# A change to a kernel

A Trainium2 kernel in Tile for eight cores. Each change is traced through the code before it is run; then its result is given, and at the end why.

## The inputs

From the reference program:

~~~python
D_MODEL = 1024
BATCH = 1
SEQ = 1024
DEPTH = 2
GROUP_WIDTH = D_MODEL // 2
D_MIX = 3 * GROUP_WIDTH
BLOCK = 128
RMS_EPS = 1e-6
NEG_INF = -1e30
MLA_HEADS = 8
MLA_NOPE_DIM = 64
MLA_ROPE_DIM = 32
MLA_QK_DIM = MLA_NOPE_DIM + MLA_ROPE_DIM
MLA_V_DIM = 64
MLA_Q_LORA = 256
MLA_KV_LORA = 128
ROPE_THETA = 10000.0
CONV_DIM = GROUP_WIDTH
CONV_WIDTH = 3
SWA_HEADS = 8
SWA_KV_HEADS = 2
SWA_GROUP = SWA_HEADS // SWA_KV_HEADS
SWA_HEAD_DIM = 64
SWA_WINDOW = 128
IN_SPLITS = (
    MLA_Q_LORA, MLA_KV_LORA, MLA_ROPE_DIM, GROUP_WIDTH,
    CONV_DIM, CONV_DIM, CONV_DIM, GROUP_WIDTH,
    SWA_HEADS * SWA_HEAD_DIM, SWA_KV_HEADS * SWA_HEAD_DIM,
    SWA_KV_HEADS * SWA_HEAD_DIM, GROUP_WIDTH,
)
IN_COLS = sum(IN_SPLITS)
kernel_name = "hymba_mla_shortconv_swa_hybrid"
_drawn_inputs = setup_float32
def setup_float32(seed: int = 0) -> dict:
    key = jax.random.key(0)
    ks = jax.random.split(key, 14)
    f32 = jnp.float32
    def nrm(k, shape, scale):
        return jax.random.normal(k, shape, f32) * scale
    def gain(k, n):
        return 1.0 + 0.02 * jax.random.normal(k, (DEPTH, n), f32)
    return {
        "x": jax.random.normal(ks[0], (BATCH, SEQ, D_MODEL), f32),
        "norm_g": gain(ks[1], D_MODEL),
        "w_in": nrm(ks[2], (DEPTH, D_MODEL, IN_COLS), D_MODEL ** -0.5),
        "mla_q_a_norm": gain(ks[3], MLA_Q_LORA),
        "mla_w_qb": nrm(ks[4], (DEPTH, MLA_Q_LORA, MLA_HEADS * MLA_QK_DIM), MLA_Q_LORA ** -0.5),
        "mla_kv_a_norm": gain(ks[5], MLA_KV_LORA),
        "mla_w_kvb": nrm(ks[6], (DEPTH, MLA_KV_LORA, MLA_HEADS * (MLA_NOPE_DIM + MLA_V_DIM)), MLA_KV_LORA ** -0.5),
        "mla_q_norm": gain(ks[7], MLA_QK_DIM),
        "mla_k_norm": gain(ks[8], MLA_QK_DIM),
        "conv_w": nrm(ks[9], (DEPTH, CONV_WIDTH, CONV_DIM), CONV_WIDTH ** -0.5),
        "swa_q_norm": gain(ks[10], SWA_HEAD_DIM),
        "swa_k_norm": gain(ks[11], SWA_HEAD_DIM),
        "swa_sinks": nrm(ks[12], (DEPTH, SWA_HEADS), 0.5),
        "w_out": nrm(ks[13], (DEPTH, D_MIX, D_MODEL), D_MIX ** -0.5),
    }
def setup_float32(seed=0):
    import zlib
    import numpy as np
    out = dict(_drawn_inputs(seed))
    spreads = {}
    factors = {'norm_g': 2.693,
     'mla_q_a_norm': 8.0,
     'mla_kv_a_norm': 8.0,
     'mla_q_norm': 8.0,
     'mla_k_norm': 8.0,
     'swa_q_norm': 8.0,
     'swa_k_norm': 8.0,
     'swa_sinks': 200.0}
    for name, (base, spread) in spreads.items():
        noise = np.random.default_rng([zlib.crc32(name.encode()), seed]).standard_normal(out[name].shape)
        drawn = base * np.exp(spread * noise) if base else spread * noise
        out[name] = __import__('jax').numpy.asarray(drawn.astype(out[name].dtype))
    for name, factor in factors.items():
        out[name] = (out[name] * factor).astype(out[name].dtype)
    return out
def setup_inputs():
    return {k: jnp.asarray(v).astype(jnp.bfloat16) for k, v in setup_float32(0).items()}
~~~

## The kernel

This version passes the check below. Parts that the changes do not touch are left out, as marked.

~~~python
import numpy as np
import ml_dtypes
import concourse.bass as bass
import concourse.tile as tile
from concourse import mybir
from concourse.libnrt import PhysicalAddress, get_dma_mask_from_physical, logical_to_physical_core_id
from concourse.kernels.custom_comms.operand import DstId, remote_transfer
A = mybir.AluOpType
F = mybir.ActivationFunctionType
BF = mybir.dt.bfloat16
H = mybir.dt.float16
F32 = mybir.dt.float32
X = mybir.AxisListType.X
POOL = mybir.EngineType.Pool
GROUPS = [list(range(8))]
EPS = 1e-6
# ... lines 17 to 20 left out
def _tables():
# ... lines 22 to 26 left out
    blk = np.zeros((128, 128), np.float32)
# ... lines 28 to 45 left out
    flag = np.repeat((np.arange(8) >= 2).astype(np.float32), 128)[:, None]
    t["rope"] = np.concatenate([co, co, -si, si, flag], axis=1).astype(np.float32)
# ... lines 48 to 50 left out
def kernel(tc, ins, outs):
# ... lines 52 to 59 left out
    vpid = nc.vector.partition_id()
    from contextlib import ExitStack
    with ExitStack() as es:
        cp = es.enter_context(tc.sbuf_pool(name="const", bufs=1))
        wp = es.enter_context(tc.sbuf_pool(name="w", bufs=1))
        ap_ = es.enter_context(tc.sbuf_pool(name="act", bufs=1))
        sp = es.enter_context(tc.sbuf_pool(name="small", bufs=2))
# ... lines 67 to 73 stand in the diff
        nc.scalar.dma_start(out=gx[:, 0, :], in_=ins["norm_g"][0:1, :].to_broadcast([128, 1024]))
        S_ = K()
        S_.ga = cp.tile([128, 6], BF, name="ga")
        nc.scalar.dma_start(out=S_.ga[:, 0:4], in_=ins["mla_q_a_norm"].rearrange("l (c p) -> p (l c)", p=128))
        nc.scalar.dma_start(out=S_.ga[:, 4:6], in_=ins["mla_kv_a_norm"].rearrange("l p -> p l"))
        c128 = cp.tile([128, 4, 128], BF, name="c128")
        nc.scalar.dma_start(out=c128[:].rearrange("p a b -> p (a b)"), in_=D["c128"][:, :])
        ident, blk, maskq, maskt = (c128[:, i, :] for i in range(4))
        maskw = cp.tile([128, 512], BF, name="maskw")
        nc.vector.memset(maskw[:, 0:384], 0.0)
        nc.vector.tensor_copy(out=maskw[:, 384:512], in_=maskq)
        ident16 = cp.tile([128, 128], H, name="ident16")
        nc.vector.tensor_copy(out=ident16[:], in_=ident)
        epst = cp.tile([128, 1], F32, name="epst")
        nc.vector.memset(epst[:], EPS)
        onec = cp.tile([128, 1], BF, name="onec")
        nc.vector.memset(onec[:], 1.0)
        rope = cp.tile([128, 65], F32, name="rope")
        flag = rope[:, 64:65]
        bias = [cp.tile([128, 4, 256], BF, name=f"bias{b}") for b in range(2)]
        W = [K(), K()]
        prev_dma = []
        def wload(out, in_, eng=None):
            d = (eng or nc.sync).dma_start(out=out, in_=in_)
            if len(prev_dma) >= 4:
                tc.add_manual_dep(d.ins, prev_dma[-4].ins.name,
                                  mybir.DependencyInfo(mybir.DependencyClass.Sync, mybir.DependencyReason.DATA),
                                  reason="pace")
            prev_dma.append(d)
            return d
        def load_weights(l, part):
            w = W[l]
            win = w_in[l].rearrange("(k p) n -> p k n", p=128)
            if part == 0:
                w.lat = wp.tile([128, 8, 416], BF, name=f"wlat{l}")
                w.qb = wp.tile([128, 2, 768], BF, name=f"wqb{l}")
# ... lines 110 to 114 left out
            elif part == 1:
                w.sq = wp.tile([128, 8, 256], BF, name=f"wsq{l}", tag="wsq")
                w.skv = wp.tile([128, 8, 2, 64], BF, name=f"wskv{l}", tag="wskv")
# ... lines 118 to 224 left out
        def prep_diag(l):
            w = W[l]
            w.dg = cp.tile([128, 2, 3, 128], H, name=f"dg{l}")
            for m in range(2):
                for j in range(3):
                    nc.gpsimd.tensor_scalar(out=w.dg[:, m, j, :], in0=ident16[:], scalar1=w.cwf[:, m, j:j + 1],
                                            scalar2=None, op0=A.mult)
# ... lines 232 to 244 left out
        def rsqrt(out_, in_, scale, bias_ap):
            t = sp.tile(list(in_.shape), F32, name="rs_t", tag=f"rs{in_.shape[-1]}")
            nc.scalar.activation(out=t[:], in_=in_, func=F.Ln, bias=bias_ap, scale=scale)
            nc.scalar.activation(out=out_, in_=t[:], func=F.Exp, scale=-0.5)
        def arms():
            for arm in tc.SwitchCoreId([POOL], n=512):
                me = arm.logical % 8
# ... lines 252 to 260 left out
        def pair_send(name, dst, dst_slot, src_of):
            with tc.collective(replica_groups=GROUPS, shared_outs=[dst[:]], sems=1, stream="pair",
                               alternate_barrier_sems=True) as cc:
                for me, target, arm in arms():
                    tr = []
                    for d in range(2):
# ... lines 267 to 269 left out
                        tr.append(remote_transfer(dst_ids=[DstId(rid=pa.rid, pnc=pa.pnc)], dma_engine_mask=mask,
                                                  remote_sem=cc.sems[0].sem, src=src_of(d), dst=dst_slot(me & 1)))
                    cc.remote_dma_fused(tr)
                cc.wait_inc(cc.sems[0], 16, acquire=[dst[:]], expected_ns=2500)
        def one_send(dst, src, to, stream, wide=False):
            with tc.collective(replica_groups=GROUPS, shared_outs=[dst[:]], sems=1, stream=stream,
                               alternate_barrier_sems=True) as cc:
                for me, target, arm in arms():
                    pa, mask = target(to(me))
                    assert not wide or mask.bit_count() == 16
                    cc.remote_dma_fused([remote_transfer(
                        dst_ids=[DstId(rid=pa.rid, pnc=pa.pnc)], dma_engine_mask=mask if wide else low8(mask),
                        remote_sem=cc.sems[0].sem, src=src[:], dst=dst[:])])
                cc.wait_inc(cc.sems[0], 16 if wide else 8, acquire=[dst[:]], expected_ns=2500)
        def chip(dst, src, **pat):
            with tc.collective(replica_groups=GROUPS, shared_outs=[dst[:]], sems=1, stream="chip",
                               alternate_barrier_sems=True) as cc:
                n = cc.remote_dma_broadcast_einops(dst[:], src[:], remote_sem=cc.sems[0], **pat)
                cc.wait_inc(cc.sems[0], n, acquire=[dst[:]])
        qkv_s = ap_.tile([128, 8, 258], H, name="qkv_s")
        nc.vector.memset(qkv_s[:, :, 256:258], 1.0)
        kTm = ap_.tile([128, 1024], H, name="kTm")
        nc.vector.memset(kTm[96:97, :], 1.0)
        tpar = nc.tensor.partition_id() % 2
        E_ = mybir.EngineType
        es.enter_context(tc.manual_schedule(engines={E_.PE, E_.Activation, E_.DVE, E_.Pool}))
        def gate_a(ps, shape):
            xc = ap_.tile(shape, H, name="gxc", tag="gxc", bufs=3)
            nc.vector.tensor_scalar(out=xc[:], in0=ps, scalar1=-40.0, scalar2=None, op0=A.max)
            return xc
        def gate_b(xc, shape):
            t = ap_.tile(shape, F32, name="gt", tag="gt", bufs=1)
            nc.scalar.activation(out=t[:], in_=xc[:], func=F.Exp, scale=-1.0)
            nc.scalar.activation(out=t[:], in_=t[:], func=F.Ln, bias=1.0)
            s = ap_.tile(shape, H, name="gs16", tag="gs16", bufs=2)
            nc.scalar.activation(out=s[:], in_=t[:], func=F.Exp, scale=-1.0)
            return s
        def gate_c(xc, s, shape, name):
            g = ap_.tile(shape, H, name=name, tag=name)
            nc.vector.tensor_tensor(out=g[:], in0=xc[:], in1=s[:], op=A.mult)
            return g
        warm = cp.tile([128, 512], H, name="warm")
        nc.vector.memset(warm[:], 0.0)
        def heat(n):
            pw = psF([128, 512])
            for _ in range(n):
                nc.tensor.matmul(pw[:], lhsT=warm[:, 0:128], rhs=warm[:], start=True, stop=True)
        heat(8)
        x_cur = x_bf
        for l in range(2):
            w = W[l]
            ss = sp.tile([128, 3], F32, name="ss")
            if l == 0:
# ... lines 323 to 336 stand in the diff
            hown = ap_.tile([128, 8, 128], H, name="hown", tag="hown")
            for n in range(2):
                pt = psF([128, 4, 128], H)
                for k in range(4):
                    nc.tensor.transpose(pt[:, k, :], hr[n][:, k * 128:(k + 1) * 128], ident16[:])
                if n == 0:
                    nc.vector.tensor_copy(out=hown[:, 0:4], in_=pt[:])
                else:
                    nc.scalar.copy(out=hown[:, 4:8], in_=pt[:])
            h2 = ap_.tile([128, 2, 8, 128], H, name="h2", tag="h2")
            pair_send("h", h2, lambda s: h2[:, s], lambda d: hown[:])
# ... lines 348 to 350 left out
            else:
                xg = wp.tile([128, 8, 1024], BF, name="xg", tag="wo", bufs=2)
            pl = psF([128, 3, 128])
            pm = psF([128, 64])
# ... lines 355 to 363 left out
            lsq = ap_.tile([128, 3, 128], BF, name="lsq", tag="lsq")
            nc.scalar.activation(out=lsq[:], in_=pl[:], func=F.Square)
            lat = ap_.tile([128, 3, 128], H, name="lat", tag="lat")
            for m in (2, 0, 1):
                nc.vector.tensor_scalar(out=lat[:, m, :], in0=pl[:, m, :], scalar1=w.glf[:, m:m + 1], scalar2=None,
                                        op0=A.mult)
            def gm_mm(a, b):
# ... lines 371 to 377 stand in the diff
            nc.tensor.matmul(pm[:, 33:34], lhsT=lsq[:, 2, :], rhs=onec[:], start=True, stop=True)
            nc.tensor.matmul(pm[:, 32:33], lhsT=lsq[:, 0, :], rhs=onec[:], start=True, stop=False)
            nc.tensor.matmul(pm[:, 32:33], lhsT=lsq[:, 1, :], rhs=onec[:], start=False, stop=True)
            pkvs = [psF([128, 4, 128]) for n in range(2)]
            for n in range(2):
                nc.tensor.matmul(pkvs[n][:], lhsT=lat[:, 2, :], rhs=w.kvb[:, n * 512:(n + 1) * 512],
                                 start=True, stop=True)
            pqs = []
            for n in range(2):
                pq = psF([128, 4, 96])
                for m in range(2):
                    nc.tensor.matmul(pq[:], lhsT=lat[:, m, :], rhs=w.qb[:, m, n * 384:(n + 1) * 384],
                                     start=(m == 0), stop=(m == 1))
                pqs.append(pq)
            if l == 1:
                gm_mm(3, 8)
            else:
                heat(5)
            mkr = sp.tile([128, 34], F32, name="mkr")
            nc.vector.tensor_copy(out=mkr[:], in_=pm[:, 0:34])
            eq = sp.tile([128, 1], F32, name="eq")
            nc.vector.tensor_scalar(out=eq[:], in0=mkr[:, 32:33], scalar1=EPS / 256, scalar2=EPS * EPS, op0=A.mult,
                                    op1=A.add)
            rkv = sp.tile([128, 1], F32, name="rkv")
            rsqrt(rkv[:], mkr[:, 33:34], 1.0 / 128, epst[:])
# ... lines 403 to 411 left out
            for n in range(2):
                nc.scalar.activation(out=qkv_s[:, 4 * n:4 * n + 4, 192:256], in_=pkvs[n][:, :, 64:128], func=F.Copy,
                                     scale=rkv[:])
# ... lines 415 to 436 left out
            rsqrt(rk[:], st[:, 8:16], 1.0 / 96, ek[:])
            qrope(1)
            nc.vector.tensor_reduce(out=st[:, 0:8], in_=sqq[:], axis=X, op=A.add)
            rq = sp.tile([128, 8], F32, name="rq")
            rsqrt(rq[:], st[:, 0:8], 1.0 / 96, eq[:])
            rkk = sp.tile([128, 8], F32, name="rkk")
            nc.vector.tensor_scalar(out=rkk[:], in0=rk[:], scalar1=rkv[:], scalar2=None, op0=A.mult)
            for n in range(2):
                hs = slice(4 * n, 4 * n + 4)
                nc.vector.tensor_tensor(out=qkv_s[:, hs, 96:160], in0=pkvs[n][:, :, 0:64],
                                        in1=rkk[:, hs].unsqueeze(2).to_broadcast([128, 4, 64]), op=A.mult)
            nc.vector.tensor_tensor(out=qkv_s[:, :, 160:192], in0=kt[:].unsqueeze(1).to_broadcast([128, 8, 32]),
                                    in1=rk[:].unsqueeze(2).to_broadcast([128, 8, 32]), op=A.mult)
            nc.vector.tensor_tensor(out=q1[:], in0=q1[:], in1=q2[:], op=A.add)
            for n in range(2):
                hs = slice(4 * n, 4 * n + 4)
                nc.vector.tensor_tensor(out=qkv_s[:, hs, 0:64], in0=pqs[n][:, :, 0:64],
                                        in1=rq[:, hs].unsqueeze(2).to_broadcast([128, 4, 64]), op=A.mult)
            nc.vector.tensor_tensor(out=qkv_s[:, :, 64:96], in0=q1[:],
                                    in1=rq[:].unsqueeze(2).to_broadcast([128, 8, 32]), op=A.mult)
            qkv = ap_.tile([128, 8, 258], H, name="qkv", tag="qkv")
            chip(qkv, qkv_s, rearrange="R p S f -> S p R f")
            def proj_mm(pc, wt, ms=(0, 1)):
                for m in ms:
                    for k in range(8):
# ... lines 462 to 481 stand in the diff
                                                   in1=bias[b][:, hh, :], scale=-1.0, scalar=w.nsink[:, hh:hh + 1],
                                                   op0=A.add, op1=A.min, accum_out=nms[:, hh:hh + 1])
                tmp = sp.tile([128, 4], F32, name="tmps")
                nc.vector.tensor_tensor(out=tmp[:], in0=nms[:], in1=w.nsink, op=A.subtract)
                SW[b] = (sb, nms, tmp)
            def swaexp(b):
                sb, nms, tmp = SW[b]
                ls = sp.tile([128, 4], F32, name="ls")
                p = ap_.tile([128, 4, 256], H, name="pswa", tag="pswa")
                for hh in range(4):
                    nc.scalar.activation(out=p[:, hh, :], in_=sb[:, hh, :], func=F.Exp, scale=-1.0,
                                         bias=nms[:, hh:hh + 1], accum_out=ls[:, hh:hh + 1])
                es_ = sp.tile([128, 4], F32, name="es_")
                nc.scalar.activation(out=es_[:], in_=tmp[:], func=F.Exp)
                SW[b] = (p, ls, es_)
# ... lines 497 to 508 stand in the diff
                pTs_ = ap_.tile([128, 8, 128], H, name="pTs_", tag="pTs_")
                for g in range(2):
                    pt = psF([128, 4, 128])
                    for i in range(4 * g, 4 * g + 4):
                        nc.tensor.matmul(pt[:, i % 4, :], lhsT=p[:, i // 2, (i % 2) * 128:(i % 2) * 128 + 128],
                                         rhs=dl[:, i // 2, :], start=True, stop=True)
                    if g == 0:
                        nc.vector.tensor_copy(out=pTs_[:, 0:4], in_=pt[:])
                    else:
                        nc.scalar.copy(out=pTs_[:, 4:8], in_=pt[:])
                SW[b] = pTs_
            def swa3(b):
                pTs_ = SW[b]
                po = psF([128, 2, 128])
                for hi in range(2):
                    for m in range(2):
                        for kb in range(2):
                            nc.tensor.matmul(po[64 * hi:64 * hi + 64, m, :], lhsT=vS[:, b + kb, :],
                                             rhs=pTs_[:, 2 * (2 * hi + m) + kb, :], start=(kb == 0), stop=(kb == 1))
                SW[b] = po
            def swa4(b):
                po = SW[b]
                nc.vector.tensor_tensor(out=yos[:, b], in0=po[:], in1=gsw[:, :, b * 128:(b + 1) * 128],
# ... lines 532 to 567 stand in the diff
            rsqrt(rsq_[:].rearrange("p a b -> p (a b)"), pmq[:].rearrange("p a b -> p (a b)"), 1.0, epst[:])
# ... lines 569 to 574 stand in the diff
            ptq = psF([128, 1024], H)
            ptk = psF([128, 1024], H)
            def tr(dst, c0, b0):
                for b in range(b0, b0 + 4):
                    nc.tensor.transpose(dst[0:96, b * 128:(b + 1) * 128], qkv[:, b, c0:c0 + 96], ident16[:])
            def ev(dst, src, hf, g):
                cs = slice(hf * 512, (hf + 1) * 512)
# ... lines 582 to 633 stand in the diff
                    nc.tensor.matmul(pn[0:1, i * 128:(i + 1) * 128], lhsT=nms_[t][:, i:i + 1], rhs=ident16[:],
                                     start=True, stop=True)
                nc.scalar.copy(out=qT[96:97, t * 256:(t + 1) * 256], in_=pn[0:1, 0:256])
            pTs = {}
            def sexp(t):
                for jp in range(t + 1):
                    ps = psF([128, 512])
                    last = jp == t
                    for u in range(2):
                        j = 2 * jp + u
                        kk_ = kTm[0:97, j * 128:(j + 1) * 128]
                        if not last:
                            nc.tensor.matmul(ps[:, u * 256:u * 256 + 256], lhsT=kk_, rhs=qT[0:97, t * 256:t * 256 + 256],
                                             start=True, stop=True)
                        else:
                            q0 = j * 128
                            nc.tensor.matmul(ps[:, u * 256:u * 256 + 128], lhsT=ident, rhs=maskt, start=True,
                                             stop=False)
                            nc.tensor.matmul(ps[:, u * 256:u * 256 + 128], lhsT=kk_, rhs=qT[0:97, q0:q0 + 128],
                                             start=False, stop=True)
                            if u == 0:
                                nc.tensor.matmul(ps[:, 128:256], lhsT=kk_, rhs=qT[0:97, q0 + 128:q0 + 256],
                                                 start=True, stop=True)
                    n = 384 if last else 512
                    pT = ap_.tile([128, 512], H, name="pT", tag="pT", bufs=8)
                    nc.scalar.activation(out=pT[:, 0:n], in_=ps[:, 0:n], func=F.Exp)
                    pTs[t, jp] = pT
            def pv_mm(t):
                po = psF([128, 2, 66])
                for i in range(2):
                    qb = 2 * t + i
                    for j in range(qb + 1):
                        c0 = 256 if j == 2 * t + 1 else (j % 2) * 256 + i * 128
                        nc.tensor.matmul(po[:, i, :], lhsT=pTs[t, j // 2][:, c0:c0 + 128], rhs=qkv[:, j, 192:258],
                                         start=(j == 0), stop=(j == qb))
                rl = sp.tile([128, 2, 1], F32, name="rl")
# ... lines 670 to 717 stand in the diff
            py = psF([128, 2, 256])
            for m in range(2):
# ... lines 720 to 777 stand in the diff
                        for me, target, arm in arms():
                            pa, mask = target(0)
                            cc.remote_dma_fused([remote_transfer(
                                dst_ids=[DstId(rid=pa.rid, pnc=pa.pnc)], dma_engine_mask=mask,
                                remote_sem=cc.sems[n].sem, src=x_new[:, a:b], dst=xg[:, me, a:b])])
                            if me == 0:
                                tot = 0
# ... lines 785 to 788 left out
                with tc.If(pid == 0):
                    for a, b in cuts:
                        nc.sync.dma_start(out=out[:, a:b].rearrange("(r p) d -> p r d", p=128), in_=xg[:, :, a:b])
            x_cur = x_new
~~~

## The check

Each version is built for the chip and then run in the instruction-level simulator with its race detector on. The run must end, and the outputs must be finite and agree with the reference within bounds. A version can fail by a data race, a semaphore race, a deadlock, NaN or inf, wrong values, a read of memory that it has not written, or a refusal by the build. The simulator fills memory that was never written with NaN and refuses most reads of bytes that still belong to an earlier tile. Tile gives a tile its slot at its first write; tiles of one tag take their slots in the order in which the code first writes them, while other ready work may be reordered; a deadlock over slots is found when the kernel is built.

## Change 1, to the kernel above

~~~diff
--- before.py
+++ after.py
@@ -67,7 +67,9 @@
         pp = es.enter_context(tc.psum_pool(name="ps", bufs=1))
         nc.scalar.preload_act_table_set("natural_log_exp_and_others")
         def psF(shape, dt=F32):
-            return pp.tile(shape, dt, name="psF", tag="F", bufs=8)
+            return pp.tile(shape, dt, name="psF", tag="F", bufs=6)
+        def psG(shape, dt=F32):
+            return pp.tile(shape, dt, name="psG", tag="G", bufs=2)
         x_bf = ap_.tile([128, 1024], BF, name="x_bf")
         nc.sync.dma_start(out=x_bf[:], in_=x_in)
         gx = cp.tile([128, 2, 1024], BF, name="gx")
@@ -323,14 +325,14 @@
                 xgf = ap_.tile([128, 1024], F32, name="xgf", tag="xgf")
             for i, (a, b) in enumerate(((0, 512), (512, 768), (768, 1024))):
                 junk = ap_.tile([128, 512], BF, name="junk", tag="junk")
-                nc.scalar.activation(out=junk[:, 0:b - a], in_=x_cur[:, a:b], func=F.Square, accum_out=ss[:, i:i + 1])
-            for n in range(2):
-                sl = slice(n * 512, (n + 1) * 512)
-                nc.vector.tensor_tensor(out=xgf[:, sl], in0=x_cur[:, sl], in1=gx[:, l, sl], op=A.mult)
+                nc.scalar.activation(out=junk[:, 0:b - a], in_=x_cur[:, a:b], func=F.Square, scale=1.0 / 32,
+                                     accum_out=ss[:, i:i + 1])
             sst = sp.tile([128, 1], F32, name="sst")
-            nc.vector.tensor_reduce(out=sst[:], in_=ss[:], axis=X, op=A.add)
+            nc.vector.tensor_scalar(out=sst[:], in0=ss[:, 0:1], scalar1=ss[:, 1:2], scalar2=EPS, op0=A.add, op1=A.add)
+            for a, b in ((0, 512), (512, 768), (768, 1024))[l:]:
+                nc.vector.tensor_tensor(out=xgf[:, a:b], in0=x_cur[:, a:b], in1=gx[:, l, a:b], op=A.mult)
             r = sp.tile([128, 1], F32, name="r")
-            rsqrt(r[:], sst[:], 1.0 / 1024, epst[:])
+            rsqrt(r[:], ss[:, 2:3], 1.0, sst[:])
             hr = [ap_.tile([128, 512], H, name=f"hr{n}", tag=f"hr{n}") for n in range(2)]
             nc.vector.tensor_scalar(out=hr[0][:], in0=xgf[:, 0:512], scalar1=r[:], scalar2=None, op0=A.mult)
             nc.scalar.activation(out=hr[1][:], in_=xgf[:, 512:1024], func=F.Copy, scale=r[:])
@@ -371,7 +373,7 @@
                 for k in range(a, b):
                     nc.tensor.matmul(pg[:], lhsT=hown[:, k, :], rhs=w.gm[:, k, :], start=(k == 0), stop=(k == 7))
             if l == 1:
-                pg = psF([128, 512])
+                pg = psG([128, 512])
                 gm_mm(0, 3)
             else:
                 heat(2)
@@ -462,20 +464,23 @@
                         nc.tensor.matmul(pc[:, m], lhsT=wt[:, k, m * 128:(m + 1) * 128], rhs=h2[:, :, k, :],
                                          start=(k == 0), stop=(k == 7))
             def ptile():
-                return psF([128, 2, 2, 128])
+                return psG([128, 2, 2, 128])
             def fl(pc):
                 return pc[:].rearrange("p m b c -> p m (b c)")
             yoc = ap_.tile([128, 2, 2, 128], BF, name="yoc", tag="yoc")
             yos = ap_.tile([128, 2, 2, 128], H, name="yos", tag="yos")
             SW = {}
-            def swa1(b):
-                nms = sp.tile([128, 4], F32, name="nms")
+            def swa1_pe(b):
                 pss = [psF([128, 2, 256]) for i in range(2)]
                 for m in range(2):
                     for i in range(2):
                         lo = 64 * i
                         nc.tensor.matmul(pss[i][:, m, :], lhsT=qT2[lo:lo + 64, m, b, :],
                                          rhs=kT[lo:lo + 64, b * 128:b * 128 + 256], start=True, stop=True)
+                SW[b] = pss
+            def swa1_dv(b):
+                pss = SW[b]
+                nms = sp.tile([128, 4], F32, name="nms")
                 sb = ap_.tile([128, 4, 256], F32, name="sb", tag="sb")
                 for hh in (0, 2, 1, 3):
                     nc.vector.tensor_tensor_reduce(out=sb[:, hh, :], in0=pss[hh // 2][:, hh % 2, :],
@@ -497,12 +502,12 @@
             def swa1b(b):
                 p, ls, es_ = SW[b]
                 nc.vector.tensor_tensor(out=ls[:], in0=ls[:], in1=es_[:], op=A.add)
-                rls = sp.tile([128, 4], F32, name="rls")
-                nc.vector.reciprocal(out=rls[:], in_=ls[:])
+                rls = sp.tile([128, 4], H, name="rls")
+                with nc.allow_low_precision(reason="scales an fp16 identity"):
+                    nc.vector.reciprocal(out=rls[:], in_=ls[:])
                 dl = ap_.tile([128, 4, 128], H, name="dl", tag="dl")
-                for s in range(4):
-                    nc.vector.tensor_scalar(out=dl[:, s, :], in0=ident16[:], scalar1=rls[:, s:s + 1], scalar2=None,
-                                            op0=A.mult)
+                nc.vector.tensor_tensor(out=dl[:], in0=ident16[:].unsqueeze(1).to_broadcast([128, 4, 128]),
+                                        in1=rls[:].unsqueeze(2).to_broadcast([128, 4, 128]), op=A.mult)
                 SW[b] = (p, dl)
             def swa2(b):
                 p, dl = SW[b]
@@ -532,36 +537,38 @@
                                         op=A.mult)
             if l == 0:
                 prep_small2()
-            pk = psF([128, 512])
-            for k in range(8):
-                nc.tensor.matmul(pk[0:64, 0:256].rearrange("p (a b) -> p a b", a=2), lhsT=w.skv[:, k, 0, :],
-                                 rhs=h2[:, :, k, :], start=(k == 0), stop=(k == 7))
-            ssk = ap_.tile([64, 256], BF, name="ssk", tag="ssk")
-            nc.scalar.activation(out=ssk[:], in_=pk[0:64, 0:256], func=F.Square)
-            pv = psF([128, 2, 64])
+            pkv = psF([128, 2, 2, 64])
             for b in range(2):
                 for k in range(8):
-                    nc.tensor.matmul(pv[:, b, :], lhsT=h2[:, b, k, :], rhs=w.skv[:, k, 1, :], start=(k == 0),
-                                     stop=(k == 7))
-            nc.tensor.matmul(pk[0:64, 256:512], lhsT=blk[0:64, 0:64], rhs=ssk[:], start=True, stop=True)
-            ha = ap_.tile([128, 196], H, name="ha", tag="ha")
+                    nc.tensor.matmul(pkv[:, b], lhsT=h2[:, b, k, :], rhs=w.skv[:, k], start=(k == 0), stop=(k == 7))
+            ssk = sp.tile([128, 2], F32, name="ssk")
+            for b in range(2):
+                jk = ap_.tile([128, 64], BF, name="jk", tag="jk")
+                nc.scalar.activation(out=jk[:], in_=pkv[:, b, 0, :], func=F.Square, scale=0.125,
+                                     accum_out=ssk[:, b:b + 1])
             vS = ap_.tile([128, 3, 64], H, name="vS", tag="vS")
-            nc.scalar.copy(out=vS[:, 1:3, :], in_=pv[:])
-            nc.scalar.copy(out=ha[:, 128:192], in_=pv[:, 1, :])
-            rsk = ap_.tile([64, 256], F32, name="rsk", tag="rsk")
-            rsqrt(rsk[:], pk[0:64, 256:512], 1.0, epst[0:64, :])
-            kT = ap_.tile([128, 384], H, name="kT", tag="kT")
-            for hf in range(2):
-                nc.vector.tensor_tensor(out=kT[64 * hf:64 * hf + 64, 128:384], in0=pk[0:64, 0:256], in1=rsk[:],
-                                        op=A.mult)
-            nc.vector.tensor_copy(out=ha[:, 0:128], in_=kT[:, 256:384])
+            nc.scalar.copy(out=vS[:, 1:3, :], in_=pkv[:, :, 1, :])
+            rsk = sp.tile([128, 2], F32, name="rsk")
+            rsqrt(rsk[:], ssk[:], 1.0, epst[:])
+            krow = ap_.tile([128, 2, 2, 64], H, name="krow", tag="krow")
+            for b in range(2):
+                nc.vector.tensor_scalar(out=krow[:, b], in0=pkv[:, b, 0:1, :].to_broadcast([128, 2, 64]),
+                                        scalar1=rsk[:, b:b + 1], scalar2=None, op0=A.mult)
             psq = ptile()
             proj_mm(psq, w.sq)
             ssq = ap_.tile([128, 2, 256], BF, name="ssq", tag="ssq")
             nc.scalar.activation(out=ssq[:], in_=fl(psq), func=F.Square)
+            ptkk = psF([128, 2, 128], H)
+            for b in range(2):
+                nc.tensor.transpose(ptkk[:, b, :], krow[:, b].rearrange("p a b -> p (a b)"), ident16[:])
+            kT = ap_.tile([128, 384], H, name="kT", tag="kT")
+            nc.vector.tensor_copy(out=kT[:, 128:384], in_=ptkk[:].rearrange("p a b -> p (a b)"))
+            ha = ap_.tile([128, 196], H, name="ha", tag="ha")
+            nc.gpsimd.tensor_copy(out=ha[:, 128:192], in_=vS[:, 2, :])
+            nc.gpsimd.tensor_copy(out=ha[:, 0:128], in_=kT[:, 256:384])
             U = ap_.tile([128, 2, 260], H, name="U", tag="U")
             pc2 = ptile()
-            proj_mm(pc2, w.c[:, :, 2, :])
+            proj_mm(pc2, w.c[:, :, 2, :], (0,))
             pmq = psF([128, 2, 256])
             nc.tensor.matmul(pmq[:], lhsT=blk, rhs=ssq[:], start=True, stop=True)
             rsq_ = ap_.tile([128, 2, 256], F32, name="rsq_", tag="rsq_")
@@ -569,6 +576,7 @@
             qT2 = ap_.tile([128, 2, 2, 128], H, name="qT2", tag="qT2")
             nc.vector.scalar_tensor_tensor(out=qT2[:].rearrange("p a b c -> p a (b c)"), in0=fl(psq), scalar=w.gsw,
                                            in1=rsq_[:], op0=A.mult, op1=A.mult)
+            proj_mm(pc2, w.c[:, :, 2, :], (1,))
             csb = ap_.tile([128, 2, 256], H, name="csb", tag="csb")
             nc.scalar.copy(out=csb[:], in_=fl(pc2))
             qT = ap_.tile([128, 1024], H, name="qT", tag="qT")
@@ -582,52 +590,41 @@
                 if g == "q":
                     nc.vector.tensor_scalar(out=dst[0:96, cs], in0=src[0:96, cs], scalar1=w.gcol, scalar2=None,
                                             op0=A.mult)
-                elif hf:
-                    nc.vector.tensor_copy(out=dst[0:96, cs], in_=src[0:96, cs])
                 else:
                     nc.scalar.copy(out=dst[0:96, cs], in_=src[0:96, cs])
-            tr(ptk, 96, 0)
-            tr(ptk, 96, 4)
-            tr(ptq, 0, 4)
-            tr(ptq, 0, 0)
-            ev(kTm, ptk, 0, "k")
-            ev(kTm, ptk, 1, "k")
-            ev(qT, ptq, 1, "q")
-            ev(qT, ptq, 0, "q")
-            pc0 = ptile()
-            proj_mm(pc0, w.c[:, :, 0, :])
-            nc.vector.tensor_tensor(out=U[:, :, 2:258], in0=fl(pc0), in1=csb[:], op=A.mult)
-            nc.vector.tensor_copy(out=ha[:, 192:196].rearrange("p (a b) -> p a b", a=2), in_=U[:, :, 256:258])
-            hl = ap_.tile([128, 196], H, name="hl", tag="hl")
-            one_send(hl, ha, lambda me: (me + 2) % 8, "pair")
-            prep_diag(l)
-            if l == 1:
-                gmx = gate_a(pg[:], [128, 512])
             o_s = ap_.tile([128, 8, 64], H, name="o_s", tag="o_s")
             nms_ = {}
-            def smax(t):
+            def smax_pe(t):
                 two = t >= 2
-                nm = sp.tile([128, 2], F32, name="nm", bufs=4)
-                nm2 = sp.tile([128, 2], F32, name="nm2") if two else None
-                for i in range(2):
-                    qb = 2 * t + i
-                    d0 = qb * 128
-                    for kh in range(1 + two):
+                pss = {}
+                for kh in range(1 + two):
+                    for i in range(2):
+                        d0 = (2 * t + i) * 128
                         a = kh * 512
                         n = min(d0 + 128, a + 512) - a
-                        ps = psF([128, 512])
-                        nc.tensor.matmul(ps[:, 0:n], lhsT=qT[0:96, d0:d0 + 128], rhs=kTm[0:96, a:a + n],
+                        pss[kh, i] = psF([128, 512])
+                        nc.tensor.matmul(pss[kh, i][:, 0:n], lhsT=qT[0:96, d0:d0 + 128], rhs=kTm[0:96, a:a + n],
                                          start=True, stop=True)
+                nms_[t] = pss
+            def smax_dv(t):
+                two = t >= 2
+                pss = nms_[t]
+                nm = sp.tile([128, 2], H, name="nm", bufs=4)
+                nm2 = sp.tile([128, 2], F32, name="nm2") if two else None
+                for kh in range(1 + two):
+                    for i in range(2):
+                        n = min((2 * t + i) * 128 + 128, kh * 512 + 512) - kh * 512
+                        ps = pss[kh, i]
                         if kh < two:
                             nc.vector.tensor_reduce(out=nm2[:, i:i + 1], in_=ps[:, 0:n], axis=X, op=A.max, negate=True)
                         else:
                             sj = ap_.tile([128, 512], BF, name="sj", tag="sj")
-                            nc.vector.tensor_tensor_reduce(
-                                out=sj[:, 0:n], in0=ps[:, 0:n], in1=maskw[:, 512 - n:512], scale=-1.0,
-                                scalar=nm2[:, i:i + 1] if two else 3e38, op0=A.add, op1=A.min, accum_out=nm[:, i:i + 1])
-                nmh = sp.tile([128, 2], H, name="nmh", bufs=4)
-                nc.vector.tensor_copy(out=nmh[:], in_=nm[:])
-                nms_[t] = nmh
+                            with nc.allow_low_precision(reason="a maximum, rounded once"):
+                                nc.vector.tensor_tensor_reduce(
+                                    out=sj[:, 0:n], in0=ps[:, 0:n], in1=maskw[:, 512 - n:512], scale=-1.0,
+                                    scalar=nm2[:, i:i + 1] if two else 65504.0, op0=A.add, op1=A.min,
+                                    accum_out=nm[:, i:i + 1])
+                nms_[t] = nm
             def aug(t):
                 pn = psF([128, 512])
                 for i in range(2):
@@ -670,48 +667,70 @@
                 nc.vector.reciprocal(out=rl[:], in_=po[:, :, 64:65])
                 nc.vector.tensor_tensor(out=o_s[:, 2 * t:2 * t + 2, :], in0=po[:, :, 0:64],
                                         in1=rl[:].to_broadcast([128, 2, 64]), op=A.mult)
+            for h_ in range(2):
+                tr(ptk, 96, 4 * h_)
+            for h_ in (1, 0):
+                tr(ptq, 0, 4 * h_)
+            ev(kTm, ptk, 0, "k")
+            ev(kTm, ptk, 1, "k")
+            ev(qT, ptq, 1, "q")
+            ev(qT, ptq, 0, "q")
+            swa1_pe(1)
+            pc0 = ptile()
+            proj_mm(pc0, w.c[:, :, 0, :], (0,))
+            swa1_dv(1)
+            smax_pe(3)
+            proj_mm(pc0, w.c[:, :, 0, :], (1,))
+            smax_dv(3)
+            swaexp(1)
+            nc.vector.tensor_tensor(out=U[:, :, 2:258], in0=fl(pc0), in1=csb[:], op=A.mult)
+            nc.gpsimd.tensor_copy(out=ha[:, 192:196].rearrange("p (a b) -> p a b", a=2), in_=U[:, :, 256:258])
+            hl = ap_.tile([128, 196], H, name="hl", tag="hl")
+            one_send(hl, ha, lambda me: (me + 2) % 8, "pair")
+            prep_diag(l)
+            smax_pe(2)
+            pc3 = ptile()
+            proj_mm(pc3, w.c[:, :, 3, :], (0,))
+            aug(3)
+            smax_dv(2)
+            swa1b(1)
+            sexp(3)
+            smax_pe(1)
+            proj_mm(pc3, w.c[:, :, 3, :], (1,))
+            smax_dv(1)
+            aug(2)
+            sexp(2)
+            cgx = gate_a(fl(pc3), [128, 2, 256])
+            smax_pe(0)
+            swa2(1)
+            smax_dv(0)
+            pv_mm(3)
+            aug(1)
+            nc.gpsimd.tensor_copy(out=kT[:, 0:128], in_=hl[:, 0:128])
+            nc.gpsimd.tensor_copy(out=vS[:, 0, :], in_=hl[:, 128:192])
+            nc.gpsimd.tensor_scalar(out=U[:, :, 0:2], in0=hl[:, 192:196].rearrange("p (a b) -> p a b", a=2),
+                                    scalar1=flag, scalar2=None, op0=A.mult)
             psg = ptile()
-            pc3 = ptile()
-            smax(3)
-            swa1(1)
-            smax(2)
-            aug(3)
-            proj_mm(pc3, w.c[:, :, 3, :], (0,))
-            sexp(3)
-            smax(1)
-            aug(2)
-            proj_mm(pc3, w.c[:, :, 3, :], (1,))
-            swaexp(1)
-            sexp(2)
-            swa1b(1)
-            cgx = gate_a(fl(pc3), [128, 2, 256])
-            smax(0)
-            aug(1)
             proj_mm(psg, w.sg, (0,))
-            pv_mm(3)
             sexp(1)
-            swa2(1)
-            nc.vector.tensor_copy(out=kT[:, 0:128], in_=hl[:, 0:128])
-            nc.vector.tensor_copy(out=vS[:, 0, :], in_=hl[:, 128:192])
-            nc.vector.tensor_scalar(out=U[:, :, 0:2], in0=hl[:, 192:196].rearrange("p (a b) -> p a b", a=2),
-                                    scalar1=flag, scalar2=None, op0=A.mult)
-            swa1(0)
             aug(0)
+            swa1_pe(0)
+            pv_mm(2)
+            swa1_dv(0)
+            sexp(0)
             proj_mm(psg, w.sg, (1,))
-            pv_mm(2)
-            sexp(0)
-            swaexp(0)
             cgs = gate_b(cgx, [128, 2, 256])
             pv_mm(1)
-            swa3(1)
-            sgx = gate_a(fl(psg), [128, 2, 256])
+            swaexp(0)
             pv_mm(0)
             o_r = ap_.tile([128, 8, 64], H, name="o_r", tag="o_r")
             chip(o_r, o_s, rearrange="R p S f -> S p R f")
-            swa1b(0)
+            swa3(1)
+            sgx = gate_a(fl(psg), [128, 2, 256])
+            sgc = gate_c(cgx, cgs, [128, 2, 256], "sgc")
             pc1 = ptile()
             proj_mm(pc1, w.c[:, :, 1, :])
-            sgc = gate_c(cgx, cgs, [128, 2, 256], "sgc")
+            swa1b(0)
             sgs = gate_b(sgx, [128, 2, 256])
             gb = ap_.tile([128, 2, 256], H, name="gb", tag="gb")
             nc.vector.tensor_tensor(out=gb[:], in0=fl(pc1), in1=sgc[:], op=A.mult)
@@ -720,58 +739,65 @@
                 for j in range(3):
                     nc.tensor.matmul(py[:, m, :], lhsT=w.dg[:, m, j, :], rhs=U[:, m, j:j + 256], start=(j == 0),
                                      stop=(j == 2))
-            if l == 0:
-                pg = psF([128, 512])
-                gm_mm(0, 8)
-                gmx = gate_a(pg[:], [128, 512])
             swa2(0)
             for m in range(2):
                 nc.vector.tensor_tensor(out=yoc[:, :, m, :], in0=py[:, m, :].rearrange("p (b c) -> p b c", b=2),
                                         in1=gb[:, m, :].rearrange("p (b c) -> p b c", b=2), op=A.mult)
+            if l == 0:
+                pg = psG([128, 512])
+                gm_mm(0, 8)
+                gmx = gate_a(pg[:], [128, 512])
             gsw = gate_c(sgx, sgs, [128, 2, 256], "gswa")
             swa4(1)
+            prt = ap_.tile([128, 1024], H, name="prt", tag="prt")
+            oth = ap_.tile([128, 1024], H, name="oth", tag="oth")
+            pps = [psG([128, 512]) for n in range(2)]
+            def g_mm(ps, who, cols, cs, last):
+                for c in cs:
+                    nc.tensor.matmul(ps, lhsT=(yoc, yos)[c // 2][:, bass.ds(who, 1), c % 2, :].rearrange("p a b -> p (a b)"),
+                                     rhs=w.o[:, c, cols], start=(c == 0), stop=(c == last))
+            for n in range(2):
+                g_mm(pps[n][:], 1 - tpar, slice(n * 512, (n + 1) * 512), (0, 1), 3)
             swa3(0)
+            cuts = ((0, 512), (512, 768), (768, 1024)) if l == 0 else ((0, 256), (256, 640), (640, 1024))
+            pos = [psF([128, 512]) for _ in cuts]
+            g_mm(pos[0][:, 0:cuts[0][1]], tpar, slice(0, cuts[0][1]), (0, 1), 9)
             swa4(0)
+            for n in range(2):
+                g_mm(pps[n][:], 1 - tpar, slice(n * 512, (n + 1) * 512), (2, 3), 3)
+            nc.scalar.copy(out=oth[:, 0:512], in_=pps[0][:])
+            nc.vector.tensor_copy(out=oth[:, 512:1024], in_=pps[1][:])
             gms = gate_b(gmx, [128, 512])
             gm = gate_c(gmx, gms, [128, 512], "gm")
             ym = ap_.tile([128, 512], H, name="ym", tag="ym")
             nc.vector.tensor_tensor(out=ym[:], in0=o_r[:].rearrange("p a b -> p (a b)"), in1=gm[:], op=A.mult)
-            prt = ap_.tile([128, 1024], H, name="prt", tag="prt")
-            oth = ap_.tile([128, 1024], H, name="oth", tag="oth")
-            pps = [psF([128, 512]) for n in range(2)]
-            def g_mm(ps, who, n, cs):
-                sl = slice(n * 512, (n + 1) * 512)
-                for c in cs:
-                    nc.tensor.matmul(ps[n][:], lhsT=(yoc, yos)[c // 2][:, bass.ds(who, 1), c % 2, :].rearrange("p a b -> p (a b)"),
-                                     rhs=w.o[:, c, sl], start=(c == 0), stop=(c == 3))
-            for cs in ((0, 1), (2, 3)):
-                for n in range(2):
-                    g_mm(pps, 1 - tpar, n, cs)
-            for n in range(2):
-                sl = slice(n * 512, (n + 1) * 512)
-                nc.scalar.copy(out=oth[:, sl], in_=pps[n][:])
             one_send(prt, oth, lambda me: me ^ 1, "pair", wide=True)
+            g_mm(pos[0][:, 0:cuts[0][1]], tpar, slice(0, cuts[0][1]), (2, 3), 9)
             pt = psF([128, 4, 128], H)
             for i in range(4):
                 nc.tensor.transpose(pt[:, i, :], ym[:, i * 128:(i + 1) * 128], ident16[:])
             ymT = ap_.tile([128, 4, 128], H, name="ymT", tag="ymT")
             nc.vector.tensor_copy(out=ymT[:], in_=pt[:])
+            for (a, b), ps in list(zip(cuts, pos))[1:]:
+                g_mm(ps[:, 0:b - a], tpar, slice(a, b), (0, 1, 2, 3), 9)
             xr = ap_.tile([128, 1024], F32, name="xr", tag="xr")
-            for n in range(2):
-                sl = slice(n * 512, (n + 1) * 512)
-                nc.vector.tensor_tensor(out=xr[:, sl], in0=x_cur[:, sl], in1=prt[:, sl], op=A.add)
             x_new = ap_.tile([128, 1024], F32 if l == 0 else BF, name=f"x_new{l}", tag="x_new")
             if l == 0:
                 xgf = ap_.tile([128, 1024], F32, name="xgf", tag="xgf")
-            for (a, b) in ((0, 512), (512, 768), (768, 1024)) if l == 0 else ((0, 256), (256, 640), (640, 1024)):
-                po_ = psF([128, 512])
-                for c in range(8):
-                    lhs = ((yoc, yos)[c // 2][:, bass.ds(tpar, 1), c % 2, :].rearrange("p a b -> p (a b)") if c < 4
-                           else ymT[:, c - 4, :])
-                    nc.tensor.matmul(po_[:, 0:b - a], lhsT=lhs, rhs=w.o[:, c, a:b], start=(c == 0), stop=(c == 7))
-                nc.vector.tensor_tensor(out=x_new[:, a:b], in0=po_[:, 0:b - a], in1=xr[:, a:b], op=A.add)
+            def vadd(o, i0, i1):
+                nc.vector.tensor_tensor(out=o, in0=i0, in1=i1, op=A.add)
+            for i, ((a, b), ps) in enumerate(zip(cuts, pos)):
+                for c in range(4):
+                    nc.tensor.matmul(ps[:, 0:b - a], lhsT=ymT[:, c, :], rhs=w.o[:, 4 + c, a:b], start=False, stop=(c == 3))
+                if i < 2:
+                    vadd(xr[:, a:b], ps[:, 0:b - a], x_cur[:, a:b])
+                    vadd(x_new[:, a:b], xr[:, a:b], prt[:, a:b])
+                else:
+                    vadd(xr[:, a:b], x_cur[:, a:b], prt[:, a:b])
+                    if l == 0:
+                        nc.vector.tensor_tensor(out=xgf[:, 0:512], in0=x_new[:, 0:512], in1=gx[:, 1, 0:512], op=A.mult)
+                    vadd(x_new[:, a:b], ps[:, 0:b - a], xr[:, a:b])
             if l == 1:
-                cuts = ((0, 256), (256, 640), (640, 1024))
                 with tc.collective(replica_groups=GROUPS, shared_outs=[xg[:]], sems=3, stream="fin",
                                    alternate_barrier_sems=True) as cc:
                     for n, (a, b) in enumerate(cuts):
~~~

### Trace

1. The hunks, in order.
 - PSUM: tag F goes from 8 slots to 6, and a new tag G has 2.
 - Layer head: Square gets scale 1/32; `sst` is built from two columns plus EPS; `rsqrt` takes `ss[:, 2:3]` with bias `sst`; the `xgf` products run over `[l:]`.
 - `pg` of layer 1 and `ptile` move to G.
 - `swa1` splits into `swa1_pe` and `swa1_dv`.
 - `rls` becomes fp16, and `dl` is one broadcast multiply.
 - Window keys: `pkv`, `ssk`, `krow`, `ptkk`, `kT`; the halo copies into `ha` move to Pool.
 - `pc2` is projected in two halves.
 - `smax` splits, `nm` becomes fp16, and the early block with `gmx` for layer 1 goes.
 - The middle is reordered; the `hl` copies move to Pool.
 - Tail: `pps` in G, three `pos` tiles, `xr` and `x_new` interleaved per cut, and part of the next `xgf` computed early.

2. Layer head. Is the mean still right? Squares are scaled by (1/32)^2 = 1/1024. `sst` = ss0 + ss1 + EPS, and Ln sees 1.0 * ss2 + sst, the full mean plus EPS. For l = 0 all three `xgf` cuts are written. For l = 1 the slice `[1:]` writes 512..1024, and 0..512 comes from the tail line `out=xgf[:, 0:512], in0=x_new[:, 0:512]`, issued at i = 2 of layer 0 after cut (0,512) was added. It closes.

3. Tag G, 2 slots, in writing order for layer 0: psq, pc2, pc0, pc3, psg, pc1, pg, pps0, pps1. psq is last read by the `qT2` line before pc0; pc2 by `csb` before pc0; pc0 by the `U` line before pc3; pc3 by `cgx` before psg; psg by `sgx` before pc1; pc1 by `gb` and pg by `gate_a` before pps. No more than two are live with later readers. In layer 1 pg comes first, and its last access needs a separate look (step 5).

4. Tag F, 6 slots. In the latent part pm, two pkvs, two pqs and the `heat(5)` tile make six; pl was last read by `lat` among the printed lines. Lines 403 to 411 and 415 to 436 are left out. Later: swa1_pe(1) holds 2, read by swa1_dv(1) before smax_pe(3) takes 4. smax_pe(2) holds 4 and aug(3) adds 1, giving 5. smax_pe(0) holds 2 and swa2(1) adds 2. In the tail swa3(0)'s po and three pos are 4, and `pt` replaces po after swa4(0). pT, with 8 slots, reaches 4 + 3 = 7 before `pv_mm(3)` gives four back. No cycle here.

5. Layer 1's gate: who writes `gmx`? The removed lines are `if l == 1:` / `gmx = gate_a(pg[:], [128, 512])`. The only call added for it stands under `if l == 0:`. In the printed code `gms = gate_b(gmx, [128, 512])` for l = 1 therefore uses the Python name left from layer 0. The tag `gxc` has 3 slots: cgx, sgx and gmx of layer 0, then cgx and sgx of layer 1. The old gmx stays live to its layer 1 reads, and the two new tiles fit beside it. So the bytes are valid but belong to layer 0, and layer 1's `pg` is computed and never read. That is a fault of wrong values, if the kernel runs.

6. Window keys. pkv[:, b] is [128, 128] from h2 tokens; the groups b = 0 and b = 1 run one after the other in disjoint columns of one bank. The Trainium skill's PSUM page says that `first_mm` clears bits, not data, so the finished b = 0 columns survive. Square with 0.125 gives 1/64. krow holds the 64 keys twice, and its transpose fills all 128 partitions of kT[:, 128:384]. swa1_pe(1) reads kT[:, 128:384]; swa1_pe(0) reads 0..256 after the Pool copy from hl. Pool touches only SBUF here. It closes.

7. fp16 choices. `ls` plus `es_` is at least about 1, as the minimum in `nms` takes in the sink, so 1/ls lies in fp16 range. `nm` starts from 65504.0, fp16's largest value, and both accumulations are under `allow_low_precision`. Each vadd reads one PSUM input and one SBUF input. These close.

8. Accumulation in pos. The first matmul has start at c = 0; c = 1, 2, 3 and the four `ymT` matmuls add with start=False. Each pos tile has its own bank, and the PSUM page says that a matmul without `first_mm` adds where the bit is set. The other groups between them write other tiles. It closes.

9. Tail adds against slots. `x_new` is `ap_.tile(..., name=f"x_new{l}", tag="x_new")` from `ap_`, which has `bufs=1`; no `bufs` is given at the tile. Layer 0 and layer 1 thus share one slot. At the end of layer 0 `x_cur = x_new`, so during l = 1 `x_cur` is x_new0, the holder of that slot. Layer 0 itself has `x_cur = x_bf`, another tag.

10. Is x_cur finished before x_new1 is first written? The removed loop wrote all of `xr` from `x_cur` before any write of `x_new`. The new order on DVE for l = 1, cuts (0,256), (256,640), (640,1024):
 - i = 0: `vadd(xr[:, a:b], ps[:, 0:b - a], x_cur[:, a:b])` reads x_new0[0:256].
 - i = 0: `vadd(x_new[:, a:b], xr[:, a:b], prt[:, a:b])` is the first write of x_new1 and needs the slot.
 - i = 1: the first vadd reads x_new0[256:640].
 - i = 2: `vadd(xr[:, a:b], x_cur[:, a:b], prt[:, a:b])` reads x_new0[640:1024].

 x_new0 is released only after all its accessors, the i = 1 and i = 2 reads among them.

11. Could the later reads go ahead of that write? `tc.manual_schedule(engines={E_.PE, E_.Activation, E_.DVE, E_.Pool})` names DVE, so those adds stand in written order. The write at i = 0 waits for the slot, the slot for the reads at i = 1 and i = 2, and those stand behind the write on the same queue. That is a cycle, present in layer 1 on every core, independent of timing.

12. Other tail tags: `xgf` has one slot too, but layer 0's first xgf is last read for `hr`, before its successor's first write. `xr`, `prt` and `oth` have no reader from the previous layer left. These close.

13. Ranking. The one-slot cycle on `x_new` is certain and is met while the kernel is built, since slots are assigned then. The stale `gmx` would give wrong values only in a run, so it ranks second. No illegal operand was found. The forecast is a deadlock over the slot of tag `x_new`.

Verdict before the run: it deadlocks (chance of passing: 3 in 100).

### Result

The version deadlocked.

~~~text
concourse.bass_interp.DeadlockException: Deadlock detected!
Tile x_new1_4842 (needed by I-4848, InstTensorTensor from kernel.py::788) is waiting for a slot of tag 'x_new' of pool 'act' (bufs=1); all of that tag's slots are held by x_new0_2564.
If the tiles on a line above must be live at the same time, raise bufs= for their tag or give some of them another tag.
Core 0, ins I-4853, InstTensorTensor from kernel.py::788 deadlocked waiting for instruction I-4848, InstTensorTensor from kernel.py::788 to start in instruction I-4853
Core 0, ins I-4854, InstTensorTensor from kernel.py::788 deadlocked waiting for instruction I-4853, InstTensorTensor from kernel.py::788 to complete in instruction I-4854
Core 0, ins I-4865, BassTileSwitchBlock from kernel.py::252 deadlocked waiting for instruction I-4848, InstTensorTensor from kernel.py::788 to complete in instruction I-4865
Core 0, ins I-5442, BassTileSwitchBlock from kernel.py::252 deadlocked waiting for instruction I-4854, InstTensorTensor from kernel.py::788 to complete in instruction I-5442
Core 0, ins I-5442, BassTileSwitchBlock from kernel.py::252 deadlocked waiting for instruction I-4874, InstRemoteDMAHostgenTriggerAnt from kernel.py::806 to start in instruction I-5442
Core 0, ins I-5442, BassTileSwitchBlock from kernel.py::252 deadlocked waiting for instruction I-5151, InstRemoteDMAHostgenTriggerAnt from kernel.py::806 to start in instruction I-5442
Core 0, ins I-5442,
~~~

## Trying a fix

Steps 9 to 11 found it: I-4848, the first write of x_new1_4842, waits for tag 'x_new' (bufs=1), held by x_new0_2564; I-4853 waits behind it. The patch lends x_new1 the idle xgf slot and restores step 5's missing `gmx`, early enough to free pg's G slot for pc2.

~~~diff
--- before.py
+++ after.py
@@ -538,4 +538,6 @@
             if l == 0:
                 prep_small2()
+            if l == 1:
+                gmx = gate_a(pg[:], [128, 512])
             pkv = psF([128, 2, 2, 64])
             for b in range(2):
@@ -782,5 +784,5 @@
                 g_mm(ps[:, 0:b - a], tpar, slice(a, b), (0, 1, 2, 3), 9)
             xr = ap_.tile([128, 1024], F32, name="xr", tag="xr")
-            x_new = ap_.tile([128, 1024], F32 if l == 0 else BF, name=f"x_new{l}", tag="x_new")
+            x_new = ap_.tile([128, 1024], F32 if l == 0 else BF, name=f"x_new{l}", tag="x_new" if l == 0 else "xgf")
             if l == 0:
                 xgf = ap_.tile([128, 1024], F32, name="xgf", tag="xgf")
~~~

Layer 1's `xgf` is last read for `hr` among the printed lines, so x_new1 finds a free slot while x_new0 stays readable, at no extra space. `gmx` takes one of three gxc slots beside cgx and sgx, and its read of pg precedes pc2, so two G slots suffice. The remaining risk is a hidden fault in the reordered middle, the fp16 rounding or a left-out line; passing is likelier than not. Chance of passing: 82 in 100.

The patched version passed the check.

The run confirms the two hunks together; the patched version was not run on a chip, and neither hunk was tested alone. The patch cures the slot cycle for the check and, by the printed lines, gives layer 1 its own gate, with no part of the change given up. For `x_new`, the added order is that x_new1 waits for layer 1's `xgf`, read for `hr` at the layer's head. That no left-out line reads it later is assumed.

## Why change 1 failed

The rule comes from the code and the message: a one-slot tag is released after the last access of its holder. The first kernel shared the tag safely, because its loop filled all of `xr` from `x_cur` before any `x_new` write.

The rule for the gate comes from Python: a name assigned only under `if l == 0:` still holds layer 0's tile in layer 1. Before the change, `if l == 1:` assigned it anew.

On a chip. The build stops while the instructions are being ordered, so no program exists and nothing reaches a chip.

The trace in hindsight. The forecast was right. Steps 9 to 11 decided it.

One sentence of step 7 is false: "Each vadd reads one PSUM input and one SBUF input." `vadd(x_new[:, a:b], xr[:, a:b], prt[:, a:b])` and `vadd(xr[:, a:b], x_cur[:, a:b], prt[:, a:b])` read two SBUF tiles; what holds is that no vadd reads two PSUM inputs. Step 7 is also too broad on `nm`: its minimum starts from 65504.0 only for t below 2, and from `nm2` otherwise. Its words "both accumulations" are loose as well: of the two fp16 results under `allow_low_precision`, `rls` is a reciprocal and only `nm` is accumulated. None of these slips touches the forecast. Step 4 rested partly on left-out lines for the latent part.

The stale `gmx` of step 5 follows from the printed lines and was never run to its effect, since the one try mended it together with the slot. The pass of the patched version bears out the fp16 and key-path steps within the check's bounds; it does not show what the stale gate alone would have done.

To carry over. When a change interleaves reads of an old tile with writes of its successor, check whether both share a one-slot tag and whether every read of the old tile stands before the successor's first write on an engine with fixed order. When it removes a per-layer assignment, check that each layer still assigns the name before its use.
